# A change to a kernel

A Trainium2 kernel in Tile for eight cores. Each change is traced through the code before it is run; then its result is given, and at the end why.

## The inputs

From the reference program:

~~~python
D_MODEL = 1024
BATCH = 1
SEQ = 2048
DEPTH = 1
DEC_BATCH = 1
DEC_SEQ = 512
PAST_LEN = 128
GRID_W = 64
Q_BLOCK = 128
ROPE_THETA = 10000.0
EPS = 1e-6
A_HEADS = 8
A_KV_HEADS = 2
A_HEAD_DIM = 64
A_WIDTH = A_HEADS * A_HEAD_DIM
B_HEADS = 8
B_NOPE = 64
B_ROPE = 32
B_V = 64
B_Q_RANK = 384
B_KV_RANK = 256
B_WIDTH = B_HEADS * B_V
IN_SIZES = (A_HEADS * A_HEAD_DIM, A_KV_HEADS * A_HEAD_DIM, A_KV_HEADS * A_HEAD_DIM, A_WIDTH,
            B_Q_RANK, B_KV_RANK, B_ROPE, B_WIDTH, D_MODEL, D_MODEL)
IN_WIDTH = sum(IN_SIZES)
kernel_name = 'hybrid_gqa_mla_encoder'
_drawn_inputs = setup_float32
def setup_float32(seed: int = 0) -> dict:
    key = jax.random.key(0)
    ks = jax.random.split(key, 20)
    f32 = jnp.float32
    def nrm(k, shape, s):
        return jax.random.normal(k, shape, f32) * s
    def gain(k, d):
        return 1.0 + 0.02 * jax.random.normal(k, (DEPTH, d), f32)
    return {
        'x_prompt': jax.random.normal(ks[0], (BATCH, SEQ, D_MODEL), f32),
        'x_sample': jax.random.normal(ks[1], (DEC_BATCH, DEC_SEQ, D_MODEL), f32),
        'c_prompt': jax.random.normal(ks[2], (BATCH, D_MODEL), f32),
        'c_sample': jax.random.normal(ks[3], (DEC_BATCH, D_MODEL), f32),
        'ada_w': nrm(ks[4], (DEPTH, D_MODEL, 3 * D_MODEL), 0.2 * D_MODEL ** -0.5),
        'ada_b': nrm(ks[5], (DEPTH, 3 * D_MODEL), 0.02),
        'pre_norm_g': gain(ks[6], D_MODEL),
        'post_norm_g': gain(ks[7], D_MODEL),
        'w_in': nrm(ks[8], (DEPTH, D_MODEL, IN_WIDTH), D_MODEL ** -0.5),
        'a_q_norm_g': gain(ks[9], A_HEAD_DIM),
        'a_k_norm_g': gain(ks[10], A_HEAD_DIM),
        'b_q_norm_g': gain(ks[11], B_Q_RANK),
        'b_q_up': nrm(ks[12], (DEPTH, B_Q_RANK, B_HEADS * (B_NOPE + B_ROPE)), B_Q_RANK ** -0.5),
        'b_kv_norm_g': gain(ks[13], B_KV_RANK),
        'b_kv_up': nrm(ks[14], (DEPTH, B_KV_RANK, B_HEADS * (B_NOPE + B_V)), B_KV_RANK ** -0.5),
        'a_out': nrm(ks[15], (DEPTH, A_WIDTH, D_MODEL), A_WIDTH ** -0.5),
        'b_out': nrm(ks[16], (DEPTH, B_WIDTH, D_MODEL), B_WIDTH ** -0.5),
        'w_o': nrm(ks[17], (DEPTH, D_MODEL, D_MODEL), D_MODEL ** -0.5),
    }
def setup_float32(seed=0):
    import zlib
    import numpy as np
    out = dict(_drawn_inputs(seed))
    spreads = {}
    factors = {'pre_norm_g': 8.0,
     'post_norm_g': 8.0,
     'a_q_norm_g': 8.0,
     'a_k_norm_g': 8.0,
     'b_q_norm_g': 8.0,
     'b_kv_norm_g': 8.0}
    for name, (base, spread) in spreads.items():
        noise = np.random.default_rng([zlib.crc32(name.encode()), seed]).standard_normal(out[name].shape)
        drawn = base * np.exp(spread * noise) if base else spread * noise
        out[name] = jnp.asarray(drawn.astype(out[name].dtype))
    for name, factor in factors.items():
        out[name] = (out[name] * factor).astype(out[name].dtype)
    return out
def setup_inputs():
    return {k: jnp.asarray(v).astype(jnp.bfloat16) for k, v in setup_float32(0).items()}
~~~

## The kernel

This version passes the check below.

~~~python
import numpy as np
import ml_dtypes
from concourse import bass, mybir
from concourse.libnrt import PhysicalAddress
from concourse.replica_groups import get_dma_mask_from_physical, logical_to_physical_core_id
BF = mybir.dt.bfloat16
FH = mybir.dt.float16
F32 = mybir.dt.float32
ACT = mybir.ActivationFunctionType
ALU = mybir.AluOpType
AX = mybir.AxisListType
GROUPS = [list(range(8))]
EPS = 1e-6
CORES = ("core_a", "core_b", "hbm")
T = 320
def input_shard_spec():
    return {
        "x_prompt": (None, CORES, None),
        "x_sample": (None, CORES, None),
        "ada_w": (None, None, CORES),
        "ada_b": (None, CORES),
    }
def _rope(n, d_rot):
    tok = np.arange(n)
    row, col = (tok // 64).astype(np.float32), (tok % 64).astype(np.float32)
    d_axis = d_rot // 2
    inv = (np.float32(10000.0) ** (-np.arange(0, d_axis, 2, dtype=np.float32) / d_axis)).astype(np.float32)
    ang = np.concatenate([row[:, None] * inv, col[:, None] * inv], axis=-1)
    return np.cos(ang).astype(np.float32), np.sin(ang).astype(np.float32)
def _tables():
    out = np.zeros((8, 128, 4, T), np.float32)
    for i, d in enumerate((64, 32)):
        c, s = _rope(2048, d)
        half = d // 2
        p = np.arange(128) % d
        sign = np.where(p < half, -1.0, 1.0).astype(np.float32)
        for core in range(8):
            toks = np.concatenate([256 * core + np.arange(256), 64 * core + np.arange(64)])
            out[core, :, 2 * i] = c[toks][:, p % half].T
            out[core, :, 2 * i + 1] = s[toks][:, p % half].T * sign[:, None]
    return out
def _consts():
    i = np.arange(128)
    ident = np.eye(128)
    bones = (i[:, None] // 64 == i[None, :] // 64).astype(float)
    p64 = (i[:, None] == (i[None, :] // 64) * 64 + (i[None, :] % 64 + 32) % 64).astype(float)
    ones = np.ones((128, 128))
    p32 = (i[:, None] == (i[None, :] // 32) * 32 + (i[None, :] % 32 + 16) % 32).astype(float)
    neg_a = np.zeros((128, 128))
    neg_a[:, 64] = -1 / 64
    neg_b = np.zeros((128, 128))
    neg_b[:, 96] = -1 / 64
    return np.concatenate([ident, bones, p64, ones, p32, neg_a, neg_b], 1).astype(ml_dtypes.bfloat16)
def kernel(tc, ins, outs):
    nc = tc.nc
    pid = nc.sync.partition_id()
    tables = nc.inline_tensor(_tables(), name="rope_tables")
    consts = nc.inline_tensor(_consts(), name="const_mats")
    dA = nc.dram_tensor("send_a", [8, 64, 2, T], FH)
    dBn = nc.dram_tensor("send_bn", [8, 64, 2, T], FH)
    dBr = nc.dram_tensor("send_br", [8, 32, 2, T], FH)
    from contextlib import ExitStack
    with ExitStack() as es:
        sb = es.enter_context(tc.sbuf_pool(name="sb", bufs=1))
        wk = es.enter_context(tc.sbuf_pool(name="wk", bufs=2))
        ps = es.enter_context(tc.psum_pool(name="ps", bufs=2))
        ps1 = es.enter_context(tc.psum_pool(name="ps1", bufs=1))
        early = ExitStack()
        ea = early.enter_context(tc.sbuf_pool(name="ea", bufs=1))
        def w8(name, n=512):
            return sb.tile([128, 8, n], BF, name=name, tag="w8", bufs=7)
        def psT():
            return ps.tile([128, 2, 512], F32, name="psT", tag="T")
        def psS(shape, dt=F32):
            return ps.tile(shape, dt, name="psS", tag="S")
        def psM(shape, dt=F32):
            return ps1.tile(shape, dt, name="psM", tag="M")
        mm = nc.tensor.matmul
        act = nc.scalar.activation
        nc.scalar.preload_act_table_set("natural_log_exp_and_others")
        flat = lambda k: ins[k][0].rearrange("(b p) -> b p", p=128)
        ld = nc.sync.dma_start
        lda = nc.scalar.dma_start
        ldp = nc.gpsimd.dma_start
        rowc = ea.tile([19, 128], BF, name="rowc")
        rows = ea.tile([23, 128], BF, name="rows")
        cst = sb.tile([128, 7 * 128], BF, name="cst")
        ada = ea.tile([128, 8, 384], BF, name="ada", tag="early0")
        xt = sb.tile([128, 3, 1024], BF, name="xt")
        lda(out=rowc[0:8], in_=flat("c_prompt"))
        ld(out=rowc[8:16], in_=flat("c_sample"))
        lda(out=rowc[16:19], in_=flat("ada_b"))
        ld(out=cst[:, 0:128], in_=consts[:, 0:128])
        ld(out=xt[:, 0:2], in_=ins["x_prompt"][0].rearrange("(t p) d -> p t d", p=128))
        lda(out=xt[0:64, 2], in_=ins["x_sample"][0])
        ld(out=ada[:], in_=ins["ada_w"][0].rearrange("(b p) n -> p b n", p=128))
        w_in = ins["w_in"][0].rearrange("(b p) n -> p b n", p=128)
        wKV = w8("wKV", 256)
        lda(out=wKV[:], in_=w_in[:, :, 512:768])
        ss = sb.tile([128, 3], F32, name="ss")
        nc.vector.memset(ss[:], 1.0)
        ident, bones, p64, ones, p32, neg_a, neg_b = [cst[:, i * 128:(i + 1) * 128] for i in range(7)]
        identh = sb.tile([128, 128], FH, name="identh")
        nc.vector.tensor_copy(identh[:], ident)
        QK = {"A": sb.tile([128, 8, 2, 256], FH, name="QKA"), "B": sb.tile([128, 8, 2, 256], FH, name="QKB")}
        QS = {"A": sb.tile([128, 2, 8, 64], FH, name="QSA"), "B": sb.tile([128, 2, 8, 64], FH, name="QSB")}
        KD = {"A": 64, "B": 96}
        V = {k: sb.tile([128, 8, 3, 65], BF, name="V" + k) for k in "AB"}
        VS = {k: sb.tile([128, 4, 65], BF, name="VS" + k) for k in "AB"}
        mod = sb.tile([128, 24, 2], F32, name="mod")
        epst = sb.tile([128, 1], F32, name="epst")
        nc.vector.memset(epst[:], EPS)
        mhalf = sb.tile([128, 1], F32, name="mhalf")
        nc.vector.memset(mhalf[:], -0.5)
        vsA = ea.tile([128, 3, 8, 64], BF, name="vsA")
        nc.gpsimd.memset(vsA[64:128, 2], 0.0)
        vsB = ea.tile([128, 3, 8, 64], BF, name="vsB")
        nc.gpsimd.memset(vsB[64:128, 2], 0.0)
        coll = ExitStack()
        cc = coll.enter_context(tc.collective(replica_groups=GROUPS, sems=1, shared_outs=[mod[:]]))
        def send_qk(k, d, lo, n, sem):
            src = d[:].rearrange("s d x t -> (s d) x t")
            tot = cc.remote_dma_broadcast_einops(QK[k][lo:lo + n], src[:, :, 0:256], remote_sem=sem,
                                                 rearrange="R (S d) x t -> S d R x t", strict_dest=False)
            tot += cc.remote_dma_broadcast_einops(QS[k][lo:lo + n], src[:, :, 256:T], remote_sem=sem,
                                                  rearrange="R (S d) x t -> S d x R t", strict_dest=False)
            return tot
        pv = psS([128, 19], BF)
        nc.tensor.transpose(pv[:], rowc[:], ident[0:19, 0:19])
        vec1 = sb.tile([128, 19], F32, name="vec1")
        nc.vector.tensor_copy(vec1[:], pv[:])
        e = sb.tile([128, 16], F32, name="e_c")
        act(e[:], vec1[:, 0:16], ACT.Exp, scale=-1.0)
        nc.vector.tensor_scalar_add(e[:], e[:], 1.0)
        nc.vector.reciprocal(e[:], e[:])
        sc = sb.tile([128, 16], BF, name="sc")
        nc.vector.tensor_mul(sc[:], e[:], vec1[:, 0:16])
        pm = psS([128, 3, 2])
        for j in range(3):
            for b in range(8):
                mm(pm[:, j], lhsT=ada[:, b, j * 128:(j + 1) * 128],
                   rhs=sc[:].rearrange("p (s b) -> p b s", s=2)[:, b], start=b == 0, stop=b == 7)
        modl = sb.tile([128, 3, 2], F32, name="modl")
        nc.vector.tensor_tensor(modl[:], pm[:], vec1[:, 16:19].unsqueeze(2).to_broadcast([128, 3, 2]), op=ALU.add)
        inc = cc.remote_dma_broadcast_einops(mod[:], modl[:], remote_sem=cc.sems[0], repeat="R p j s -> S p (R j) s")
        cc.wait_inc(cc.sems[0], inc, acquire=[mod[:]])
        for k in "AB":
            eng = nc.vector if k == "A" else nc.gpsimd
            eng.memset(QK[k][KD[k]:128], 0.0)
            eng.memset(QS[k][KD[k]:128], 0.0)
            nc.gpsimd.memset(QK[k][KD[k]:KD[k] + 1, :, 1], 64.0)
            nc.gpsimd.memset(QS[k][KD[k]:KD[k] + 1, 1], 64.0)
            nc.vector.memset(V[k][:, :, :, 64:65], 1.0)
            nc.vector.memset(VS[k][:, :, 64:65], 1.0)
        coll.close()
        cc = coll.enter_context(tc.collective(
            replica_groups=GROUPS, sems=2, shared_outs=[d[k][:] for k in "AB" for d in (QK, QS, V)]))
        ld(out=rows[0:8], in_=flat("pre_norm_g"))
        ld(out=rows[8:9].rearrange("o (a d) -> o a d", a=2), in_=ins["a_q_norm_g"][:, :].unsqueeze(1).to_broadcast([1, 2, 64]))
        ld(out=rows[9:10].rearrange("o (a d) -> o a d", a=2), in_=ins["a_k_norm_g"][:, :].unsqueeze(1).to_broadcast([1, 2, 64]))
        ld(out=rows[10:13], in_=flat("b_q_norm_g"))
        ld(out=rows[13:15], in_=flat("b_kv_norm_g"))
        ld(out=rows[15:23], in_=flat("post_norm_g"))
        ld(out=cst[:, 128:896], in_=consts[:, 128:896])
        def after_mod(t):
            nc.vector.tensor_copy(t[:, 0, 0:2], modl[:, 0])
            return t
        wQ = after_mod(w8("wQ"))
        ld(out=wQ[:], in_=w_in[:, :, 0:512])
        cs = after_mod(ea.tile([128, 4, T], F32, name="cs"))
        ld(out=cs[:], in_=tables[bass.ds(pid, 1)].rearrange("o p k t -> (o p) k t"))
        wB0 = after_mod(w8("wB0"))
        ld(out=wB0[:], in_=w_in[:, :, 1280:1792])
        wB1 = after_mod(w8("wB1", 160))
        ld(out=wB1[:], in_=w_in[:, :, 1792:1952])
        kvup = after_mod(ea.tile([128, 2, 1024], BF, name="kvup", tag="early0"))
        ld(out=kvup[:], in_=ins["b_kv_up"][0].rearrange("(b p) n -> p b n", p=128))
        pv = psS([128, 23], BF)
        nc.tensor.transpose(pv[:], rows[:], ident[0:23, 0:23])
        vec = sb.tile([128, 23], F32, name="vec")
        nc.vector.tensor_copy(vec[:], pv[:])
        xn = ea.tile([128, 3, 1024], FH, name="xn", tag="early1")
        np_of = [128, 128, 64]
        for t in range(3):
            n = np_of[t]
            if t == 1:
                nc.vector.tensor_tensor_reduce(xn[0:n, t], xt[0:n, t], xt[0:n, t], 1.0, 0.0, op0=ALU.mult, op1=ALU.add,
                                               accum_out=ss[0:n, t:t + 1])
            else:
                act(xn[0:n, t], xt[0:n, t], ACT.Square, accum_out=ss[0:n, t:t + 1])
        lnx = sb.tile([128, 3], F32, name="lnx")
        act(lnx[:], ss[:], ACT.Ln, scale=1.0 / 1024, bias=epst[:])
        rx = sb.tile([128, 3], F32, name="rx")
        act(rx[:], lnx[:], ACT.Exp, scale=-0.5)
        for t in range(3):
            n = np_of[t]
            if t == 2:
                act(xn[0:n, t], xt[0:n, t], ACT.Copy, scale=rx[0:n, t:t + 1])
            else:
                nc.vector.tensor_scalar_mul(xn[0:n, t], xt[0:n, t], rx[0:n, t:t + 1])
        pts = []
        for b in (0, 6):
            tile_ = ps.tile([128, 2, 1024], FH, name="psT", tag="T")
            pts += [tile_[:, u, i * T:(i + 1) * T] for u in range(2) for i in range(3)]
        for t in range(3):
            n = np_of[t]
            for b in range(8):
                nc.tensor.transpose(pts[b][:, t * 128:t * 128 + n], xn[0:n, t, b * 128:(b + 1) * 128], identh[0:n, 0:n])
        gs = sb.tile([128, 8, 2], F32, name="gs")
        nc.vector.scalar_tensor_tensor(gs[:], mod[:, 8:16], 1.0, vec[:, 0:8].unsqueeze(2).to_broadcast([128, 8, 2]),
                                       op0=ALU.add, op1=ALU.mult)
        hT = sb.tile([128, 8, T], FH, name="hT")
        for b in range(8):
            for s, sl in ((0, slice(0, 256)), (1, slice(256, T))):
                if b in (3, 4, 5):
                    act(hT[:, b, sl], pts[b][:, sl], ACT.Identity, scale=gs[:, b, s:s + 1], bias=mod[:, b, s:s + 1])
                else:
                    nc.vector.tensor_scalar(hT[:, b, sl], pts[b][:, sl], gs[:, b, s:s + 1], mod[:, b, s:s + 1],
                                            op0=ALU.mult, op1=ALU.add)
        def proj(dst, w):
            for b in range(8):
                mm(dst, lhsT=w(b), rhs=hT[:, b], start=b == 0, stop=b == 7)
        qup = (ea.tile([128, 3, 768], BF, name="qup", tag="early1"))
        ld(out=qup[:], in_=ins["b_q_up"][0].rearrange("(b p) n -> p b n", p=128))
        wGs = []
        for x, c in enumerate((768, 1952)):
            w = after_mod(w8("wGs%d" % x))
            ld(out=w[:], in_=w_in[:, :, c:c + 512])
            wGs.append(w)
        def rope(raw, n, perm, ci, out, rn=None):
            rp = psT()
            for i in range(n):
                mm(rp[:, i, 0:T], lhsT=perm, rhs=raw[:, i], start=True, stop=True)
            bc = lambda k: cs[:, k].unsqueeze(1).to_broadcast([128, n, T])
            t1 = wk.tile([128, 2, T], F32, name="t1")
            t2 = wk.tile([128, 2, T], F32, name="t2")
            nc.gpsimd.tensor_tensor(t1[:, 0:n], raw, bc(ci), op=ALU.mult)
            nc.vector.tensor_tensor(t2[:, 0:n], rp[:, 0:n, 0:T], bc(ci + 1), op=ALU.mult)
            if rn is None:
                nc.vector.tensor_tensor(out, t1[:, 0:n], t2[:, 0:n], op=ALU.add)
            else:
                nc.vector.tensor_tensor(t1[:, 0:n], t1[:, 0:n], t2[:, 0:n], op=ALU.add)
                nc.vector.tensor_tensor(out, t1[:, 0:n], rn, op=ALU.mult)
        qf = ea.tile([128, 4, T], FH, name="qf")
        kf = ea.tile([128, 1, T], FH, name="kf")
        wq = lambda b: (lambda kb: wQ[:, kb, b * 128:(b + 1) * 128])
        wk_ = lambda kb: wKV[:, kb, 0:128]
        dv = lambda d, h, x: d[h::2, :, x].rearrange("b d t -> d b t")
        raws, sqs = {}, {}
        def a_proj(grp):
            n = len(grp)
            pq = psT()
            for i, g in enumerate(grp):
                proj(pq[:, i, 0:T], wk_ if g == "k" else wq(g))
            raw = raws[grp] = ea.tile([128, 2, T], FH, name="raw", bufs=3)
            gc = 9 if grp[0] == "k" else 8
            act(raw[:, 0:n], pq[:, 0:n, 0:T], ACT.Copy, scale=vec[:, gc:gc + 1])
            sq = sqs[grp] = ea.tile([128, 2, T], BF, name="sq", bufs=3)
            act(sq[:, 0:n], pq[:, 0:n, 0:T], ACT.Square)
        def a_v():
            for t in range(3):
                m = np_of[t]
                pvv = psS([128, 2, 64])
                for b in range(8):
                    mm(pvv[0:m], lhsT=hT[:, b, t * 128:t * 128 + m], rhs=wKV[:, b, 128:256], start=b == 0, stop=b == 7)
                nc.vector.tensor_copy(vsA[0:m, t].rearrange("p (g b) d -> p g b d", g=2),
                                      pvv[0:m].unsqueeze(2).to_broadcast([m, 2, 4, 64]))
        def a_post(grp):
            n, raw, sq = len(grp), raws[grp], sqs[grp]
            rn = wk.tile([128, 2, T], F32, name="rn")
            for i in range(n):
                pr = psS([128, T])
                mm(pr[:], lhsT=bones, rhs=sq[:, i], start=True, stop=True)
                act(rn[:, i], pr[:], ACT.Ln, scale=1.0 / 64, bias=epst[:])
            act(rn[:, 0:n], rn[:, 0:n], ACT.Exp, scale=-0.5)
            if grp[0] == "k":
                rope(raw[:, 0:n], n, p64, 0, kf[:], rn[:, 0:n])
                for h in range(2):
                    lda(out=dA[4 * h:4 * h + 4, :, 1].rearrange("b d t -> d b t"),
                        in_=kf[64 * h:64 * h + 64].to_broadcast([64, 4, T]))
            else:
                g0 = grp[0]
                rope(raw[:, 0:n], n, p64, 0, qf[:, g0:g0 + 2], rn[:, 0:n])
                for h in range(2):
                    ld(out=dA[2 * g0 + h:2 * g0 + h + 3:2, :, 0].rearrange("b d t -> d b t"),
                       in_=qf[64 * h:64 * h + 64, g0:g0 + 2])
        bqr = ea.tile([128, 3, T], FH, name="bqr")
        bkvr = ea.tile([128, 2, T], FH, name="bkvr")
        krr = ea.tile([128, 1, T], FH, name="krr")
        col = lambda c: (lambda kb: wB0[:, kb, c * 128:(c + 1) * 128] if c < 4 else wB1[:, kb, 0:128])
        wkr = lambda kb: wB1[:, kb, 32:160]
        def b_proj(b0, b1, d0, d1=None):
            pq = psT()
            for k, w in enumerate((b0, b1)):
                proj(pq[:, k, 0:T], w)
            if d1 is None:
                act(d0, pq[:, :, 0:T], ACT.Copy)
            else:
                act(d0, pq[:, 0, 0:T], ACT.Copy)
                act(d1, pq[:, 1, 0:T], ACT.Copy)
        bqn = ea.tile([128, 3, T], FH, name="bqn")
        bkvn = ea.tile([128, 2, T], FH, name="bkvn")
        def b_norm(raw, nrm, n, g0):
            sq = ea.tile([128, 3, T], BF, name="sqb", bufs=2)
            nc.vector.tensor_tensor(sq[:, 0:n], raw[:], raw[:], op=ALU.mult)
            pr = psS([128, T])
            for i in range(n):
                mm(pr[:], lhsT=ones, rhs=sq[:, i], start=i == 0, stop=i == n - 1)
            rn = ea.tile([128, T], F32, name="rnb", bufs=2)
            act(rn[:], pr[:], ACT.Ln, scale=1.0 / (128 * n), bias=epst[:])
            act(rn[:], rn[:], ACT.Exp, scale=-0.5)
            for i in range(n):
                nc.vector.scalar_tensor_tensor(nrm[:, i], raw[:, i], vec[:, g0 + i:g0 + i + 1], rn[:],
                                               op0=ALU.mult, op1=ALU.mult)
        a_proj(("k",))
        a_v()
        a_proj((0, 1))
        a_proj((2, 3))
        a_post(("k",))
        b_proj(col(3), col(4), bkvr[:, 0:2])
        a_post((0, 1))
        b_proj(col(2), wkr, bqr[:, 2], krr[:, 0])
        a_post((2, 3))
        b_proj(col(0), col(1), bqr[:, 0:2])
        i2 = cc.remote_dma_broadcast_einops(V["A"][:, :, :, 0:64], vsA[:], remote_sem=cc.sems[0],
                                            rearrange="R p t S d -> S p R t d")
        i1 = send_qk("A", dA, 0, 64, cc.sems[0])
        cc.wait_inc(cc.sems[0], i1 + i2, acquire=[QK["A"][:], QS["A"][:], V["A"][:]])
        gpb = sb.tile([128, 2, 1024], F32, name="gpb")
        def bcast_gate():
            for s in range(2):
                for hf in range(2):
                    dgs = []
                    for b in range(4):
                        dg = wk.tile([128, 128], BF, name="dg", bufs=4)
                        nc.gpsimd.tensor_scalar(dg[:], ident, gp[:, hf * 4 + b, s:s + 1], None, op0=ALU.mult)
                        dgs.append(dg)
                    yield
                    pg = psM([128, 512])
                    for b in range(4):
                        mm(pg[:, b * 128:(b + 1) * 128], lhsT=ones, rhs=dgs[b][:], start=True, stop=True)
                    act(gpb[:, s, hf * 512:(hf + 1) * 512], pg[:], ACT.Copy)
        b_norm(bkvr, bkvn, 2, 13)
        b_norm(bqr, bqn, 3, 10)
        gp = sb.tile([128, 8, 2], F32, name="gp")
        nc.vector.tensor_copy(gp[:, 0, 0:1], bqn[:, 2, 0:1])
        nc.vector.scalar_tensor_tensor(gp[:], mod[:, 16:24], 0.25, vec[:, 15:23].unsqueeze(2).to_broadcast([128, 8, 2]),
                                       op0=ALU.mult, op1=ALU.mult)
        krf = ea.tile([128, 1, T], FH, name="krf")
        rope(krr[:], 1, p32, 2, krf[:])
        lda(out=dBr[:, :, 1].rearrange("b d t -> d b t"), in_=krf[96:128].to_broadcast([32, 8, T]))
        qv = qup[:].rearrange("p c (h e) -> p c h e", e=96)
        qun = ea.tile([128, 3, 8, 64], BF, name="qun")
        qur = ea.tile([128, 3, 8, 32], BF, name="qur")
        kun = ea.tile([128, 2, 8, 64], BF, name="kun")
        kh = lambda c: kvup[:, c].rearrange("p (h e) -> p h e", e=128)
        for c in range(2):
            nc.gpsimd.tensor_copy(kun[:, c], kh(c)[:, :, 0:64])
        for c in range(3):
            nc.gpsimd.tensor_copy(qur[:, c], qv[:, c, :, 64:96])
            nc.gpsimd.tensor_copy(qun[:, c], qv[:, c, :, 0:64])
        wcol = lambda w, c, i: w[:, c].rearrange("p h e -> p (h e)")[:, i * 128:(i + 1) * 128]
        qnf = ea.tile([128, 4, T], FH, name="qnf")
        knf = ea.tile([128, 4, T], FH, name="knf")
        for i in (0, 2):
            pq = psT()
            for k in range(2):
                for c in range(2):
                    mm(pq[:, k, 0:T], lhsT=wcol(kun, c, i + k), rhs=bkvn[:, c], start=c == 0, stop=c == 1)
            act(knf[:, i:i + 2], pq[:, :, 0:T], ACT.Copy)
        for t in range(3):
            n = np_of[t]
            pvv = psS([128, 8, 64])
            for c in range(2):
                mm(pvv[0:n], lhsT=bkvn[:, c, t * 128:t * 128 + n], rhs=kh(c)[:, :, 64:128], start=c == 0, stop=c == 1)
            nc.vector.tensor_copy(vsB[0:n, t], pvv[0:n])
        qrr = ea.tile([128, 2, T], FH, name="qrr")
        qrf = ea.tile([128, 2, T], FH, name="qrf")
        pq = psT()
        for k in range(2):
            for c in range(3):
                mm(pq[:, k, 0:T], lhsT=wcol(qur, c, k), rhs=bqn[:, c], start=c == 0, stop=c == 2)
        act(qrr[:], pq[:, :, 0:T], ACT.Copy)
        rope(qrr[:], 2, p32, 2, qrf[:])
        for h in range(4):
            ld(out=dBr[h::4, :, 0].rearrange("b d t -> d b t"), in_=qrf[32 * h:32 * h + 32])
        for i in (0, 2):
            pq = psT()
            for k in range(2):
                for c in range(3):
                    mm(pq[:, k, 0:T], lhsT=wcol(qun, c, i + k), rhs=bqn[:, c], start=c == 0, stop=c == 2)
            act(qnf[:, i:i + 2], pq[:, :, 0:T], ACT.Copy)
        for h in range(2):
            sl = slice(64 * h, 64 * h + 64)
            ld(out=dv(dBn, h, 0), in_=qnf[sl])
            lda(out=dv(dBn, h, 1), in_=knf[sl])
        tot = cc.remote_dma_broadcast_einops(V["B"][:, :, :, 0:64], vsB[:], remote_sem=cc.sems[1],
                                             rearrange="R p t S d -> S p R t d")
        for d, lo, n in ((dBr, 64, 32), (dBn, 0, 64)):
            tot += send_qk("B", d, lo, n, cc.sems[1])
        cc.wait_inc(cc.sems[1], tot, acquire=[QK["B"][:], QS["B"][:], V["B"][:]])
        coll.close()
        wG, wM = [], []
        for h in range(2):
            w = w8("wG%d" % h)
            for x in range(2):
                nc.vector.tensor_copy(w[:, 0, 64 * x:64 * x + 2], bqn[:, 2, 0:2] if h else bkvn[:, 1, 0:2])
                nc.vector.tensor_copy(w[:].rearrange("p k (h x d) -> p k h x d", h=4, x=2)[:, :, :, x],
                                      wGs[x][:, :, h * 256:h * 256 + 256].rearrange("p k (h d) -> p k h d", d=64))
            wG.append(w)
        for h in range(4):
            w = w8("wM%d" % h)
            if h == 0:
                nc.vector.tensor_copy(w[:, 0, 0:2], qf[:, 2, 0:2])
            ld(out=w[:], in_=w_in[:, :, 2464 + h * 512:2464 + (h + 1) * 512])
            wM.append(w)
        wo = []
        wab = []
        for nm in ("a_out", "b_out"):
            w = sb.tile([128, 4, 1024], BF, name=nm, tag="w8", bufs=7)
            ld(out=w[:], in_=ins[nm][0].rearrange("(b p) n -> p b n", p=128))
            wab.append(w)
        for h in range(2):
            w = w8("wo%d" % h)
            ld(out=w[:], in_=ins["w_o"][0].rearrange("(b p) n -> p b n", p=128)[:, :, h * 512:h * 512 + 512])
            wo.append(w)
        early.close()
        la = es.enter_context(tc.sbuf_pool(name="la", bufs=1, reuse_waits="tile"))
        sg = sb.tile([128, 8, T], BF, name="sg")
        sm = sb.tile([128, 16, T], BF, name="sm")
        def gate(g):
            h, dst, w = (g, sg, wG) if g < 8 else (g - 8, sm, wM)
            pg = psS([128, T])
            proj(pg[:], lambda kb: w[h // 4][:, kb, (h % 4) * 128:(h % 4 + 1) * 128])
            th = wk.tile([128, T], F32, name="th", tag="rn")
            act(th[:], pg[:], ACT.Tanh, scale=0.5)
            if g < 8:
                nc.vector.scalar_tensor_tensor(dst[:, h], th[:], 1.0, pg[:], op0=ALU.add, op1=ALU.mult)
            else:
                nc.gpsimd.tensor_scalar(dst[:, h], th[:], 1.0, None, op0=ALU.add)
        ys = [la.tile([128, 8, n], BF, name="y%d" % i) for i, n in enumerate((128, 128, 64))]
        for k in "AB":
            for r in range(2):
                nc.sync.dma_start(out=VS[k][64 * r:64 * r + 64, :, 0:64], in_=V[k][0:64, r::2, 2, 0:64])
        sc_of = {"A": 64 ** -0.5, "B": 96 ** -0.5}
        neg = {"A": neg_a, "B": neg_b}
        def qcols(k, sbk, x=0, rows_=None):
            piece, g = sbk
            r = slice(0, 128) if rows_ is None else rows_
            if piece < 2:
                return QK[k][r, 4 * g:4 * g + 4, x, piece * 128:piece * 128 + 128]
            return QS[k][r, x]
        def qblk(k, sbk, i):
            piece, g = sbk
            if piece < 2:
                return QK[k][:, 4 * g + i, 0, piece * 128:piece * 128 + 128]
            return QS[k][:, 0, 2 * i:2 * i + 2].rearrange("p r t -> p (r t)")
        def kchunk(k, piece, j):
            if piece < 2:
                return QK[k][:, 2 * j:2 * j + 2, 1, 0:256]
            return QS[k][:, 1]
        def kblk(k, piece, j):
            r = slice(0, 128)
            if piece < 2:
                return QK[k][r, j // 2, 1, (j % 2) * 128:(j % 2) * 128 + 128]
            return QS[k][r, 1, 2 * j:2 * j + 2].rearrange("p r t -> p (r t)")
        def vblk(k, piece, j):
            if piece < 2:
                return V[k][:, j // 2, j % 2]
            return VS[k][:, j]
        def maxpass(k, sbk):
            piece, _ = sbk
            nch = 4 if piece < 2 else 1
            mx = wk.tile([128, 4, 2], F32, name="mx")
            if nch == 4:
                for i in range(4):
                    for c in range(0, 4, 2):
                        p = psT()
                        for u in range(2):
                            mm(p[:, u], lhsT=qblk(k, sbk, i), rhs=kchunk(k, piece, c + u), start=True, stop=True)
                        nc.vector.tensor_reduce(mx[:, i, c // 2:c // 2 + 1], p[:].rearrange("p a b -> p (a b)"),
                                                axis=AX.X, op=ALU.max)
                        yield
                m = wk.tile([128, 4], F32, name="m", bufs=3)
                nc.vector.tensor_tensor(m[:], mx[:, :, 0], mx[:, :, 1], op=ALU.max)
            else:
                m = wk.tile([128, 4], F32, name="m", bufs=3)
                for i in range(0, 4, 2):
                    p = psT()
                    for u in range(2):
                        mm(p[:, u], lhsT=qblk(k, sbk, i + u), rhs=kchunk(k, piece, 0), start=True, stop=True)
                    nc.vector.tensor_reduce(m[:, i:i + 2], p[:], axis=AX.X, op=ALU.max)
                    yield
            pm_ = psM([128, 4, 128])
            for i in range(4):
                dg = wk.tile([128, 128], BF, name="dgm", bufs=4)
                act(dg[:], ident, ACT.Copy, scale=m[:, i:i + 1])
                mm(pm_[:, i], lhsT=neg[k], rhs=dg[:], start=True, stop=True)
            r = slice(KD[k], KD[k] + 1)
            dst = qcols(k, sbk, 0, r)
            src = pm_[r].rearrange("p i t -> p (i t)").rearrange("p (r t) -> p r t", t=128 if piece < 2 else 64)
            act(dst, src, ACT.Copy)
        def attend(k, sbk, o, x):
            piece, _ = sbk
            nk = 16 if piece < 2 else 4
            po = ps1.tile([128, 4, 65], F32, name="po", tag="O")
            q = qcols(k, sbk)
            for j in range(nk):
                st = psS([128, 512])
                mm(st[:], lhsT=kblk(k, piece, j), rhs=q, start=True, stop=True)
                pt = la.tile([128, 512], BF, name="pt", bufs=6)
                act(pt[:], st[:], ACT.Exp, scale=sc_of[k])
                for i in range(4):
                    mm(po[:, i], lhsT=pt[:, i * 128:(i + 1) * 128], rhs=vblk(k, piece, j),
                       start=(j == 0 and i == 0), stop=(j == nk - 1), skip_group_check=True)
                yield
            rl = wk.tile([128, 4], F32, name="rl")
            nc.vector.reciprocal(rl[:], po[:, :, 64])
            nc.vector.tensor_tensor(o[:, :, x * 64:x * 64 + 64], po[:, :, 0:64],
                                    rl[:].unsqueeze(2).to_broadcast([128, 4, 64]), op=ALU.mult)
        order = [(0, 0), (0, 1), (1, 0), (1, 1), (2, 0)]
        todo = [(k, s) for s in order for k in "AB"]
        scan = [todo[i] for i in (0, 2, 1, 3)] + todo[4:]
        ahead = 3
        pieces = {}
        def send_piece(piece):
            inc = cc.remote_dma_broadcast_einops(ys[piece][:], pieces[piece][:], remote_sem=cc.sems[piece],
                                                 rearrange="R p S t -> S p R t")
            cc.wait_inc(cc.sems[piece], inc, acquire=[ys[piece][:]])
        def finish_piece(piece):
            n = 128 if piece < 2 else 64
            y = ys[piece]
            tok = slice(piece * 128, piece * 128 + n)
            yg = la.tile([128, 2, 4, 128], BF, name="yg", bufs=2)
            for x in range(2):
                for h in range(2):
                    src = slice(64 * x, 64 * x + 64)
                    eng = nc.gpsimd if piece == 2 else nc.vector
                    eng.tensor_tensor(yg[64 * h:64 * h + 64, x, :, 0:n], y[src, h::2], sg[src, h::2, tok], op=ALU.mult)
            mg = la.tile([128, 8, 128], BF, name="mg", bufs=2)
            for hf in range(2):
                pab = psT()[:].rearrange("p x (b t) -> p x b t", b=4)
                for x in range(2):
                    for nb in range(4):
                        cols = slice(hf * 512 + nb * 128, hf * 512 + (nb + 1) * 128)
                        for b in range(4):
                            mm(pab[:, x, nb, 0:n], lhsT=wab[x][:, b, cols], rhs=yg[:, x, b, 0:n], start=b == 0, stop=b == 3)
                ta = wk.tile([128, 4, 128], F32, name="ta", tag="t1")
                tb = wk.tile([128, 4, 128], F32, name="tb", tag="t2")
                nc.vector.tensor_tensor(ta[:, :, 0:n], pab[:, 0, :, 0:n], sm[:, hf * 4:hf * 4 + 4, tok], op=ALU.mult)
                nc.vector.tensor_tensor(tb[:, :, 0:n], pab[:, 1, :, 0:n], sm[:, 8 + hf * 4:12 + hf * 4, tok], op=ALU.mult)
                nc.vector.tensor_tensor(mg[:, hf * 4:hf * 4 + 4, 0:n], ta[:, :, 0:n], tb[:, :, 0:n], op=ALU.add)
                yield
            if piece == 0:
                both_ = psT()
                pf = [both_[:, hf] for hf in range(2)]
            else:
                pf = [psS([128, 512])[:] for _ in range(2)]
            jk = la.tile([128, 2, 512], BF, name="jk")
            s2 = wk.tile([128, 2], F32, name="s2")
            yf = la.tile([128, 2, 512], F32, name="yf")
            for hf in range(2):
                for b in range(8):
                    mm(pf[hf][0:n], lhsT=mg[:, b, 0:n], rhs=wo[hf][:, b], start=b == 0, stop=b == 7)
                act(jk[0:n, hf], pf[hf][0:n], ACT.Square, accum_out=s2[0:n, hf:hf + 1])
                nc.vector.tensor_tensor(yf[0:n, hf], pf[hf][0:n], gpb[0:n, piece // 2, hf * 512:hf * 512 + 512], op=ALU.mult)
            r2 = wk.tile([128, 2], F32, name="r2")
            nc.vector.tensor_scalar(r2[0:n, 0:1], s2[0:n, 0:1], 1.0 / (16 * 1024), EPS, op0=ALU.mult, op1=ALU.add)
            nc.vector.scalar_tensor_tensor(r2[0:n, 0:1], s2[0:n, 1:2], 1.0 / (16 * 1024), r2[0:n, 0:1],
                                           op0=ALU.mult, op1=ALU.add)
            nc.gpsimd.tensor_tensor(r2[0:n, 1:2], r2[0:n, 0:1], mhalf[0:n], op=ALU.pow)
            for hf, t in enumerate(gath[piece]):
                nc.vector.scalar_tensor_tensor(t[0:n, 0], yf[0:n, hf], r2[0:n, 1:2], xt[0:n, piece, hf * 512:hf * 512 + 512],
                                               op0=ALU.mult, op1=ALU.add)
            collect(piece)
            yield
        def collect(piece):
            n = 128 if piece < 2 else 64
            g = gath[piece]
            sems = [cc.sems[3 + 2 * piece + k] for k in range(2)]
            for arm in tc.SwitchCoreId([mybir.EngineType.Pool, mybir.EngineType.SP]):
                rank = arm.logical % 8
                phys = lambda r: logical_to_physical_core_id(arm.logical - rank + r, arm.node_id_4, trn_type="TRN2")
                root = PhysicalAddress.from_phys(phys(0), node_id=arm.node_id_4)
                masks = [get_dma_mask_from_physical(phys(r), phys(0)) for r in range(8)]
                for k, t in enumerate(g):
                    if rank:
                        if piece < 2:
                            dst = t[:, rank]
                        else:
                            dst = t[64 * (rank % 2):64 * (rank % 2) + 64, rank // 2]
                        cc.remote_dma(dst, t[0:n, 0], remote_sem=sems[k], pid=root.pnc, routing_id=root.rid,
                                      dma_engine_mask=masks[rank])
                        continue
                    fs = slice(k * 512, k * 512 + 512)
                    cc.wait_inc(sems[k], sum(bin(m).count("1") for m in masks[1:]), acquire=[t[:]])
                    if piece < 2:
                        dst = outs[0][0].rearrange("(r h p) f -> h p r f", r=8, h=2)[piece]
                    else:
                        dst = outs[1][0].rearrange("(a p) f -> p a f", p=128)
                    nc.sync.dma_start(out=dst[:, :, fs], in_=t[:])
        def both(*blocks):
            for blk in blocks:
                yield from maxpass(*blk)
        def run(it):
            for _ in it:
                pass
        sp = both(*scan[:ahead])
        bg = bcast_gate()
        for g in range(24):
            gate(g)
            if g >= 8 and g % 3 == 0:
                next(bg, None)
            for _ in range((1, 1, 2)[g % 3] if g >= 6 else 0):
                next(sp, None)
        run(sp)
        gath = [[w8("G0a"), w8("G0b")], [w8("G1a"), la.tile([128, 8, 512], BF, name="G1b")],
                [la.tile([128, 4, 512], BF, name="G2%d" % k) for k in range(2)]]
        cc = coll.enter_context(tc.collective(replica_groups=GROUPS, sems=9,
                                              shared_outs=[y[:] for y in ys] + [t[:] for t in sum(gath, [])]))
        o = None
        for idx, (k, sbk) in enumerate(todo):
            piece, g = sbk
            if k == "A":
                o = la.tile([128, 4, 128], BF, name="o", bufs=2)
            nxt = maxpass(*scan[idx + ahead]) if idx + ahead < len(todo) else iter(())
            for j, _ in enumerate(attend(k, sbk, o, 0 if k == "A" else 1)):
                if j % 2:
                    next(nxt, None)
            run(nxt)
            if k == "B":
                if g == 0:
                    pieces[piece] = la.tile([128, 8, 128 if piece < 2 else 64], BF, name="oT%d" % piece)
                po_ = psM([128, 4, 128], BF)
                for i in range(4):
                    nc.tensor.transpose(po_[:, i], o[:, i], ident)
                if piece < 2:
                    nc.vector.tensor_copy(pieces[piece][:, 4 * g:4 * g + 4], po_[:])
                else:
                    nc.vector.tensor_copy(pieces[piece][:].rearrange("p s t -> p (s t)"), po_[:].rearrange("p i t -> p (i t)"))
                if piece == 2 or g == 1:
                    send_piece(piece)
            if idx == 6:
                run(finish_piece(0))
        f1, f2 = finish_piece(1), finish_piece(2)
        for f in (f1, f1, f2, f1, f2, f2):
            next(f)
        coll.close()
~~~

## The check

Each version is built for the chip and then run in the instruction-level simulator with its race detector on. The run must end, and the outputs must be finite and agree with the reference within bounds. A version can fail by a data race, a semaphore race, a deadlock, NaN or inf, wrong values, a read of memory that it has not written, or a refusal by the build. The simulator fills memory that was never written with NaN and refuses most reads of bytes that still belong to an earlier tile. Tile gives a tile its slot at its first write; tiles of one tag take their slots in the order in which the code first writes them, while other ready work may be reordered; a deadlock over slots is found when the kernel is built.

## Change 1, to the kernel above

~~~diff
--- before.py
+++ after.py
@@ -110,8 +110,6 @@
         mod = sb.tile([128, 24, 2], F32, name="mod")
         epst = sb.tile([128, 1], F32, name="epst")
         nc.vector.memset(epst[:], EPS)
-        mhalf = sb.tile([128, 1], F32, name="mhalf")
-        nc.vector.memset(mhalf[:], -0.5)
         vsA = ea.tile([128, 3, 8, 64], BF, name="vsA")
         nc.gpsimd.memset(vsA[64:128, 2], 0.0)
         vsB = ea.tile([128, 3, 8, 64], BF, name="vsB")
@@ -535,8 +533,7 @@
             for x in range(2):
                 for h in range(2):
                     src = slice(64 * x, 64 * x + 64)
-                    eng = nc.gpsimd if piece == 2 else nc.vector
-                    eng.tensor_tensor(yg[64 * h:64 * h + 64, x, :, 0:n], y[src, h::2], sg[src, h::2, tok], op=ALU.mult)
+                    nc.gpsimd.tensor_tensor(yg[64 * h:64 * h + 64, x, :, 0:n], y[src, h::2], sg[src, h::2, tok], op=ALU.mult)
             mg = la.tile([128, 8, 128], BF, name="mg", bufs=2)
             for hf in range(2):
                 pab = psT()[:].rearrange("p x (b t) -> p x b t", b=4)
@@ -562,13 +559,11 @@
             for hf in range(2):
                 for b in range(8):
                     mm(pf[hf][0:n], lhsT=mg[:, b, 0:n], rhs=wo[hf][:, b], start=b == 0, stop=b == 7)
-                act(jk[0:n, hf], pf[hf][0:n], ACT.Square, accum_out=s2[0:n, hf:hf + 1])
+                act(jk[0:n, hf], pf[hf][0:n], ACT.Square, scale=1.0 / 128, accum_out=s2[0:n, hf:hf + 1])
                 nc.vector.tensor_tensor(yf[0:n, hf], pf[hf][0:n], gpb[0:n, piece // 2, hf * 512:hf * 512 + 512], op=ALU.mult)
             r2 = wk.tile([128, 2], F32, name="r2")
-            nc.vector.tensor_scalar(r2[0:n, 0:1], s2[0:n, 0:1], 1.0 / (16 * 1024), EPS, op0=ALU.mult, op1=ALU.add)
-            nc.vector.scalar_tensor_tensor(r2[0:n, 0:1], s2[0:n, 1:2], 1.0 / (16 * 1024), r2[0:n, 0:1],
-                                           op0=ALU.mult, op1=ALU.add)
-            nc.gpsimd.tensor_tensor(r2[0:n, 1:2], r2[0:n, 0:1], mhalf[0:n], op=ALU.pow)
+            nc.vector.tensor_scalar(r2[0:n, 0:1], s2[0:n, 0:1], EPS, None, op0=ALU.add)
+            nc.gpsimd.tensor_scalar(r2[0:n, 1:2], s2[0:n, 1:2], r2[0:n, 0:1], -0.5, op0=ALU.add, op1=ALU.pow)
             for hf, t in enumerate(gath[piece]):
                 nc.vector.scalar_tensor_tensor(t[0:n, 0], yf[0:n, hf], r2[0:n, 1:2], xt[0:n, piece, hf * 512:hf * 512 + 512],
                                                op0=ALU.mult, op1=ALU.add)
@@ -640,7 +635,7 @@
                     nc.vector.tensor_copy(pieces[piece][:].rearrange("p s t -> p (s t)"), po_[:].rearrange("p i t -> p (i t)"))
                 if piece == 2 or g == 1:
                     send_piece(piece)
-            if idx == 6:
+            if idx == 5:
                 run(finish_piece(0))
         f1, f2 = finish_piece(1), finish_piece(2)
         for f in (f1, f1, f2, f1, f2, f2):
~~~

### Trace

1. The hunks, in diff order.
   - Hunk 1 removes `mhalf` ([128,1] F32 in `sb`) and its vector memset.
   - Hunk 2 sends all four `yg` multiplies of every piece to `nc.gpsimd`; before, pieces 0 and 1 used `nc.vector`. It touches `y`, `sg` and tag `yg` (2 slots).
   - Hunk 3 gives the Square `scale=1.0 / 128`, so the content of `s2` changes. It also reduces `r2` to one vector add and one gpsimd add-and-pow.
   - Hunk 4 runs `finish_piece(0)` after `idx == 5` instead of 6. That moves its uses of PSUM tag T, wk tags t1/t2/s2/r2, la tags yg/mg/jk/yf, `gath[0]` and `cc.sems[3]`, `cc.sems[4]`.

2. Is `mhalf` still read anywhere? Its one reader was `nc.gpsimd.tensor_tensor(r2[0:n, 1:2], r2[0:n, 0:1], mhalf[0:n], op=ALU.pow)`, and that line is deleted. `epst` and its memset stay. Space shrinks, and the removed memset carried no wait for anything but that reader.

3. Are the gpsimd multiplies legal for pieces 0 and 1? `y` is an `la` tile, `sg` an `sb` tile and `yg` an `la` tile, so all are in SBUF and BF. GpSimd cannot reach PSUM, and no operand lies there. For piece 0, n=128:
   - x=0,h=0 writes `yg[0:64, 0]` from `y[0:64, 0::2]`, shape [64,4,128], with `sg[0:64, 0::2, 0:128]`.
   - x=0,h=1 writes `yg[64:128, 0]` from `y[0:64, 1::2]`.
   - x=1,h=1 writes `yg[64:128, 1]` from `y[64:128, 1::2]`.

   The four outputs cover all 128 partitions, both x and all four blocks. In each one the two inputs start at the same partition. Output and input starts differ by 64 when h differs from x. The piece 2 arm of the removed `eng` choice issued exactly those partition ranges on gpsimd, with n=64; only the free count grows to 128.

4. Do neighbouring Pool instructions expose a stale read? The Trainium skill's GPSIMD page warns that consecutive Pool instructions are not ordered across the eight cores when one reads partitions that another core wrote. None of the four reads `yg`; they read `y` (filled by the remote broadcast and acquired by `cc.wait_inc(cc.sems[piece], inc, acquire=[ys[piece][:]])`) and `sg` (written by vector in `gate`). The reader of `yg` is the matmul `rhs=yg[:, x, b, 0:n]`, a tracked cross-engine dependency for which Tile emits the semaphore.

5. Is the norm still the same number? Old: s0/16384 + EPS + s1/16384, then power -0.5. New: an ACTIVATE computes func(scale*in + bias), so each squared element is (v/128)^2 = v^2/16384, and 16·1024 = 16384. So `s2` holds both halves already divided. `r2[:,0]` = s2[:,0] + EPS, and the gpsimd op gives (s2[:,1] + r2[:,0])^-0.5. EPS enters once. The scale is a power of two, so it rounds nothing short of underflow. `accum_out` sums fp32 results, and the BF `jk` is read by nobody. The value agrees.

6. Is each operand of the new gpsimd instruction written first and legal?
   - `s2[0:n, 1:2]` comes from the hf=1 Square and `s2[0:n, 0:1]` from hf=0, both earlier in the code.
   - `r2[0:n, 0:1]` is written by vector on the line above, for the same n rows (128 or 64).
   - The output column 1 does not overlap the pointer scalar's column 0.

   An F32 pointer scalar on gpsimd `tensor_scalar` is the form of `gp[:, hf * 4 + b, s:s + 1]` in `bcast_gate`, there with a BF stream; here both are F32. One pointer with one immediate leaves no pair of pointers whose dtypes could disagree. Pow ran on gpsimd in the old `tensor_tensor`; the Trainium skill does not say whether pow as op1 of `tensor_scalar` differs. No printed rule or line refuses it, which leaves a small residual risk.

7. Does `finish_piece(0)` now come before its data? `todo` by index: 0 A(0,0), 1 B(0,0), 2 A(0,1), 3 B(0,1), 4 A(1,0), 5 B(1,0), 6 A(1,1), 7 B(1,1), 8 A(2,0), 9 B(2,0). At idx 3, k is B and g is 1, so `send_piece(0)` runs with its wait. At idx 5, g is 0: `pieces[1]` is made, its `oT1` half is filled and nothing is sent. Then finish 0 runs, two blocks after the send. `gath`, the third `cc`, `wo`, `wab`, `sm` and `gpb` are made before the loop. Is `gpb` complete? `bg` yields four times, once per s,hf. It is advanced at g=9,12,15,18,21, five calls; the fourth brings it to the last yield and the fifth finishes the last copy. Complete.

8. Can the move make a slot cycle?
   - `run(nxt)` finishes scan[8] at idx 5, so no half-run `maxpass` holds a T or M tile.
   - T (2 slots): `pab` hf=0, `pab` hf=1, then `both_`. `pab` 0 is freed by its two vector multiplies before `both_` needs it. idx 6 then takes T tiles for scan[9], and `both_` is freed by the Square and the `yf` multiply, which depend on nothing from idx 6.
   - `m` (3 slots): at the end of idx 5, the live ones have all had their diagonal copies queued, unaffected by finish.
   - `po` (1 slot): the idx 5 `po` is read by `rl` and `o` before finish.
   - `o` (2 slots): the idx 4 tile was read by the transposes at idx 5; idx 6 takes the other slot.
   - w8 (7 slots): two of wab, two wo, G0a, G0b, G1a make seven live, and the order among them is unchanged.

9. Can the cores wait on each other in a circle? On every core the sends and waits run: send 0, collect 0, send 1, send 2, then collects 1 and 2 in the tail. Before the change the same order held, because send 1 sits at idx 7, after both 5 and 6. If the root waits in `collect(0)`, it waits for the writes of seven cores, whose senders need only piece 0 from all cores; the root sent its own at idx 3. So the wait ends without any core needing send 1.

   Added Pool multiplies for piece 1 sit in the tail after send 1 and send 2. Sequence f1,f1,f2,f1,f2,f2 puts f2's multiplies before `collect(1)`, and every peer's sends precede its own tail. No cycle appears.

10. Could an early remote write land on root bytes still in use? G0a and G0b take w8 slots whose earlier tenants include gate weights. A peer reaching `collect(0)` has acquired `ys[0]`, which needs the root's send at idx 3, behind the root's PE work for the gates. The collective opened before the loop also names these tiles in `shared_outs`. Semaphores `sems[3]` and `sems[4]` stay exclusive to piece 0, and the expected sums are untouched.

11. Weighing. The arithmetic is equivalent, operands are in legal memories, and the move keeps the order of sends, collects and w8 slots. The riskiest new access is the piece 0 gpsimd read of `y`, closed by `acquire=[ys[piece][:]]` in the idx 3 send. What remains open is the add-then-pow form on gpsimd, which nothing printed forbids. The forecast is a pass.

Verdict before the run: it passes the check (chance of passing: 88 in 100).

### Result

The version was refused by the build.

~~~text
AssertionError: tensor_scalar on nc.gpsimd: op0=add and op1=pow must each be one of bypass, add, subtract, mult, max, min, is_equal, is_gt, is_ge, is_le, is_lt, the Pool engine's TENSOR_SCALAR op set (neuron-cc: NCC_IXCG966 "Instruction engine check failed (Pool)"; a bit-vector op pair is a Vector-engine-only form there, NCC_IBIR766). not_equal and the bit-vector ops run on nc.vector.tensor_scalar; divide, pow, mod and abs_max on neither engine's tensor_scalar
~~~

## Trying a fix

The message refuses `nc.gpsimd.tensor_scalar` with op0=add and op1=pow: the Pool op set it lists includes add but not pow, and it says that pow runs on neither engine's `tensor_scalar`. The change brought this form in with `op0=ALU.add, op1=ALU.pow` in `finish_piece`; steps 5 and 6 checked its value and operands, and step 6 left the op pair as an open risk. The other `nc.gpsimd.tensor_scalar` lines, in `bcast_gate` and `gate`, use only mult or add. A repair can form s2[:,0] + EPS + s2[:,1] with permitted ops and take the power by `nc.gpsimd.tensor_tensor`, which built before. Moving the old form to `nc.vector.tensor_scalar` would not do. `tensor_tensor` needs the exponent as a tensor, so `mhalf` and its memset return.

~~~diff
--- before.py
+++ after.py
@@ -111,4 +111,6 @@
         epst = sb.tile([128, 1], F32, name="epst")
         nc.vector.memset(epst[:], EPS)
+        mhalf = sb.tile([128, 1], F32, name="mhalf")
+        nc.vector.memset(mhalf[:], -0.5)
         vsA = ea.tile([128, 3, 8, 64], BF, name="vsA")
         nc.gpsimd.memset(vsA[64:128, 2], 0.0)
@@ -563,6 +565,6 @@
                 nc.vector.tensor_tensor(yf[0:n, hf], pf[hf][0:n], gpb[0:n, piece // 2, hf * 512:hf * 512 + 512], op=ALU.mult)
             r2 = wk.tile([128, 2], F32, name="r2")
-            nc.vector.tensor_scalar(r2[0:n, 0:1], s2[0:n, 0:1], EPS, None, op0=ALU.add)
-            nc.gpsimd.tensor_scalar(r2[0:n, 1:2], s2[0:n, 1:2], r2[0:n, 0:1], -0.5, op0=ALU.add, op1=ALU.pow)
+            nc.vector.scalar_tensor_tensor(r2[0:n, 0:1], s2[0:n, 0:1], EPS, s2[0:n, 1:2], op0=ALU.add, op1=ALU.add)
+            nc.gpsimd.tensor_tensor(r2[0:n, 1:2], r2[0:n, 0:1], mhalf[0:n], op=ALU.pow)
             for hf, t in enumerate(gath[piece]):
                 nc.vector.scalar_tensor_tensor(t[0:n, 0], yf[0:n, hf], r2[0:n, 1:2], xt[0:n, piece, hf * 512:hf * 512 + 512],
~~~

The pow returns to the `tensor_tensor` form that passed, and one vector `scalar_tensor_tensor` adds EPS once to both halves, which the Square's scale has already divided by 16384. Both of its inputs start at partition 0. `mhalf` takes back the space it had. What remains is a fault that the build refusal hid: the Pool multiplies for pieces 0 and 1 or the finish after idx 5. The forms match piece 2 and the sends keep their order, so a pass is likely. Chance of passing: 88 in 100.

The patched version passed the check.

The pass confirms that the refused instruction was the only obstacle to the build, and that the change's other parts, the Pool multiplies, the scaled Square and `idx == 5`, pass together with it; none was run alone, and the patched version was not run on a chip. The patch cures the fault with no added order. It gives up only the removal of `mhalf` and the fused Pool add-and-pow with its immediate exponent; the add of the second half is now on the Vector engine. The other printed gpsimd `tensor_scalar` calls need no mending.

## Why change 1 failed

The deciding rule comes from the build's message: each op of a `tensor_scalar` has to be in the op set that its engine has for that instruction, and the same ALU op being accepted in another instruction of the engine does not count. What protected these lines before change 1 was the power by `tensor_tensor` with the exponent held in `mhalf`.

On a chip. The build refuses this version, so no program exists and nothing reaches a chip.

The trace in hindsight. Step 6 went wrong. It saw the doubt about pow as op1 of `tensor_scalar` and closed it with "No printed rule or line refuses it". The absence of a rule was taken as permission, and step 11 carried that into a pass.

The printed code gave a warning. The old kernel spent a [128,1] tile and a memset on a constant exponent, though `tensor_scalar` takes an immediate. The precedent quoted, `gp[:, hf * 4 + b, s:s + 1]`, shows that a pointer scalar is legal with mult and says nothing of pow. Step 2 counted `mhalf` as an unread tile without asking why it existed.

The arithmetic of step 5 was sound, and the patched version keeps its scaling. It also keeps the move to `idx == 5`, whose order in step 7 agrees with the code. Step 9 reaches the right end, but its "the root waits in `collect(0)`" is loose: `cc.wait_inc` holds no engine there, and later accesses to the acquired tiles wait, such as the output DMA.

To carry over. When a change moves an ALU op to another instruction or engine, as by folding a Pool `tensor_tensor` with a constant tile into a `tensor_scalar` with an immediate, check each ALU op against the op set of the new instruction on that engine: pow is accepted in gpsimd `tensor_tensor` and refused in `tensor_scalar`.
